# A change to a kernel

A Trainium2 kernel in Tile. Each change is traced through the code before it is run; then its result is given, and at the end why.

## The inputs

From the reference program:

~~~python
D_MODEL = 1024
BATCH = 1
SEQ = 2048
DEPTH = 1
SSD_INNER = 1024
SSD_HEADS = 16
SSD_HEAD_DIM = 64
SSD_GROUPS = 2
SSD_STATE = 128
SSD_CONV = 4
SSD_CHUNK = 128
SSD_CONV_DIM = SSD_INNER + 2 * SSD_GROUPS * SSD_STATE
CONF_WIDTH = 512
CONF_KERNEL = 31
ATTN_HEADS = 8
ATTN_KV_HEADS = 2
ATTN_HEAD_DIM = 64
ATTN_WIDTH = ATTN_HEADS * ATTN_HEAD_DIM
ATTN_KV_WIDTH = ATTN_KV_HEADS * ATTN_HEAD_DIM
WINDOW = 128
ATTN_BLOCK = 128
N_BUCKETS = 32
MAX_DISTANCE = 128
PLE_DIM = 256
MIX_WIDTH = SSD_INNER + CONF_WIDTH + ATTN_WIDTH
EPS = 1e-6
SPLIT_SIZES = (
    SSD_INNER,
    SSD_CONV_DIM,
    SSD_HEADS,
    2 * CONF_WIDTH,
    CONF_WIDTH,
    ATTN_WIDTH,
    ATTN_KV_WIDTH,
    ATTN_KV_WIDTH,
    ATTN_WIDTH,
)
IN_WIDTH = sum(SPLIT_SIZES)
kernel_name = "hybrid_ssd_conformer_swa_parallel_block"
_drawn_inputs = setup_inputs
def setup_inputs(seed: int = 0) -> dict:
    key = jax.random.key(seed)
    ks = jax.random.split(key, 24)
    f32 = jnp.float32
    nrm = lambda k, shape, scale: jax.random.normal(k, shape, f32) * scale
    dt = jnp.exp(jax.random.uniform(ks[6], (DEPTH, SSD_HEADS), f32) * (math.log(0.1) - math.log(0.001)) + math.log(0.001))
    dt_bias = dt + jnp.log(-jnp.expm1(-dt))
    return {
        "x": nrm(ks[0], (BATCH, SEQ, D_MODEL), 1.0),
        "p": nrm(ks[1], (DEPTH, BATCH, SEQ, PLE_DIM), 1.0),
        "pre_norm_w": 1.0 + nrm(ks[2], (DEPTH, D_MODEL), 0.05),
        "w_in": nrm(ks[3], (DEPTH, D_MODEL, IN_WIDTH), D_MODEL ** -0.5),
        "ssd_conv_w": nrm(ks[4], (DEPTH, SSD_CONV, SSD_CONV_DIM), SSD_CONV ** -0.5),
        "ssd_conv_b": nrm(ks[5], (DEPTH, SSD_CONV_DIM), 0.02),
        "ssd_dt_bias": dt_bias,
        "ssd_a_log": jnp.log(jax.random.uniform(ks[7], (DEPTH, SSD_HEADS), f32, 1.0, 16.0)),
        "ssd_d": 1.0 + nrm(ks[8], (DEPTH, SSD_HEADS), 0.1),
        "ssd_norm_w": 1.0 + nrm(ks[9], (DEPTH, SSD_INNER), 0.05),
        "conf_dw_w": nrm(ks[10], (DEPTH, CONF_KERNEL, CONF_WIDTH), CONF_KERNEL ** -0.5),
        "conf_dw_b": nrm(ks[11], (DEPTH, CONF_WIDTH), 0.02),
        "conf_ln_w": 1.0 + nrm(ks[12], (DEPTH, CONF_WIDTH), 0.05),
        "conf_ln_b": nrm(ks[13], (DEPTH, CONF_WIDTH), 0.02),
        "attn_sinks": nrm(ks[14], (DEPTH, ATTN_HEADS), 0.5),
        "rel_bias": nrm(ks[15], (N_BUCKETS, ATTN_HEADS), 0.1),
        "w_out": nrm(ks[16], (DEPTH, MIX_WIDTH, D_MODEL), MIX_WIDTH ** -0.5),
        "post_norm_w": 1.0 + nrm(ks[17], (DEPTH, D_MODEL), 0.05),
        "ple_proj": nrm(ks[18], (DEPTH, PLE_DIM, D_MODEL), PLE_DIM ** -0.5),
        "ple_gate": nrm(ks[19], (DEPTH, D_MODEL, D_MODEL), D_MODEL ** -0.5),
    }
def setup_inputs(seed=0):
    import zlib
    import numpy as np
    out = dict(_drawn_inputs(seed))
    spreads = {}
    factors = {'ssd_conv_b': 2.913,
     'conf_dw_b': 8.0,
     'conf_ln_w': 5.961,
     'conf_ln_b': 28.598,
     'attn_sinks': 47.797,
     'rel_bias': 30.373,
     'ssd_d': 2.991,
     'ssd_norm_w': 3.397}
    for name, (base, spread) in spreads.items():
        noise = np.random.default_rng([zlib.crc32(name.encode()), seed]).standard_normal(out[name].shape)
        drawn = base * np.exp(spread * noise) if base else spread * noise
        out[name] = __import__('jax').numpy.asarray(drawn.astype(out[name].dtype))
    for name, factor in factors.items():
        out[name] = (out[name] * factor).astype(out[name].dtype)
    return out
~~~

## The kernel

This version passes the check below. Parts that the changes do not touch are left out, as marked.

~~~python
import math
from contextlib import ExitStack
import concourse.bass as bass
import concourse.tile as tile
from concourse import mybir
from concourse._compat import with_exitstack
F32 = mybir.dt.float32
F32R = mybir.dt.float32r
I32 = mybir.dt.int32
AF = mybir.ActivationFunctionType
ALU = mybir.AluOpType
P = 128
T = 2048
D = 1024
KD = D // P
TC = 512
NCHUNK = T // TC
NB = TC // P
EPS = 1e-6
NEG = -1e30
TILES = (
    ["dt", "k", "v", "B0", "C0", "B1", "C1"]
# ... lines 23 to 30 left out
TIDX = {n: i for i, n in enumerate(TILES)}
# ... lines 32 to 50 left out
NPAR = _n
# ... lines 52 to 67 left out
):
    nc = tc.nc
    V, A, G, PE = nc.vector, nc.scalar, nc.gpsimd, nc.tensor
    const = ctx.enter_context(tc.tile_pool(name="const", bufs=1))
    dram = ctx.enter_context(tc.tile_pool(name="dram", bufs=1, space=bass.MemoryType.DRAM))
    wp = ctx.enter_context(tc.tile_pool(name="wp", bufs=1))
    psum = ctx.enter_context(tc.tile_pool(name="psum", bufs=1, space=bass.MemoryType.PSUM))
    PSB = {"pp": 3, "m": 3, "y": 2}
    def ps(tag):
        return psum.tile([P, TC], F32, tag=tag, name=f"ps_{tag}", bufs=PSB[tag])
    act = ctx.enter_context(tc.tile_pool(name="act", bufs=8))
    wk = ctx.enter_context(tc.tile_pool(name="wk", bufs=1))
    def t512(name, dtype=F32):
        return wk.tile([P, TC], dtype, tag="t", name=name, bufs=10)
    def t1024(name):
        return wk.tile([P, 2 * TC], F32, tag="t4", name=name, bufs=4)
    def pair(t):
        return t.rearrange("p (k t) -> p k t", k=2)
    def act_tiles():
        return act.tile([P, 2, TC], F32R, tag="ah", name="ah"), act.tile([P, 2, TC], F32R, tag="al", name="al")
    y_d = dram.tile([16, P, T], F32, name="y_d")
    cg_d = dram.tile([4, P, T], F32, name="cg_d")
    acs_d = dram.tile([16, T], F32, name="acs_d")
    bias_d = dram.tile([8, P, 384], F32, name="bias_d")
    h_d = dram.tile([8, P, T], F32, name="h_d")
    cst_sb = const.tile([P, 2 * P], F32, name="cst_sb")
    nc.sync.dma_start(out=cst_sb, in_=cst)
    ident = cst_sb[:, 0:P]
    tri = cst_sb[:, P:2 * P]
    par_sb = const.tile([P, NPAR], F32, name="par_sb")
    nc.sync.dma_start(out=par_sb, in_=par)
    def pc(name, i=0, n=1):
        o, w = _par[name]
        return par_sb[:, o + i:o + i + n]
    ones = const.tile([P, P], F32, name="ones")
    V.memset(ones, 1.0)
    o, w = _par["scw"]
    V.tensor_scalar(out=par_sb[:, o:o + w + 12], in0=par_sb[:, o:o + w + 12], scalar1=0.5, scalar2=None, op0=ALU.mult)
    o, w = _par["ccw"]
    V.tensor_scalar(out=par_sb[:, o:o + w], in0=par_sb[:, o:o + w], scalar1=0.5, scalar2=None, op0=ALU.mult)
    o, w = _par["lnw"]
    V.tensor_scalar(out=par_sb[:, o:o + 8], in0=par_sb[:, o:o + 8], scalar1=0.5, scalar2=None, op0=ALU.mult)
    o, w = _par["alog"]
    A.activation(par_sb[:, o:o + w], par_sb[:, o:o + w], AF.Exp)
    def rsqrt_cols(dst, src, mul, add):
        n = src.shape[1]
        v = wk.tile([P, n], F32, tag="rs_v", name="rs_v", bufs=2)
        V.tensor_scalar(out=v, in0=src, scalar1=mul, scalar2=add, op0=ALU.mult, op1=ALU.add)
        gi = wk.tile([P, n], I32, tag="rs_i", name="rs_i", bufs=2)
        V.tensor_scalar(out=gi, in0=v.bitcast(I32), scalar1=1, scalar2=None, op0=ALU.arith_shift_right)
        g = wk.tile([P, n], F32, tag="rs_g", name="rs_g", bufs=2)
        V.tensor_scalar(out=g.bitcast(I32), in0=gi, scalar1=-1.0, scalar2=float(0x5F3759DF), op0=ALU.mult, op1=ALU.add)
        t = wk.tile([P, n], F32, tag="rs_t", name="rs_t", bufs=2)
        for it in range(3):
            V.tensor_tensor(out=t, in0=g, in1=g, op=ALU.mult)
            V.scalar_tensor_tensor(out=t, in0=t, scalar=-0.5, in1=v, op0=ALU.mult, op1=ALU.mult)
            V.scalar_tensor_tensor(out=(dst if it == 2 else g), in0=t, scalar=1.5, in1=g, op0=ALU.add, op1=ALU.mult)
    def col_sums(t):
        pst = ps("m")
        for b in range(NB):
            PE.matmul(pst[:, 2 * b:2 * b + 2], lhsT=t[:, b * P:(b + 1) * P], rhs=ones[:, 0:2], start=True, stop=True)
        return pst[:, 0:2 * NB].rearrange("p (b two) -> p b two", two=2)[:, :, 0]
    def cols():
        return wk.tile([P, NB], F32, tag="cols", name="cols", bufs=4)
    def rstd_cols(ssum, mul, add):
        r = cols()
        rsqrt_cols(r, col_sums(ssum), mul, add)
        return r
    def make_row(r):
        pt = ps("m")
        PE.transpose(pt[0:NB, 0:P], r, ident)
        rt = wk.tile([NB, P], F32, tag="rt", name="rt", bufs=2)
        A.copy(rt, pt[0:NB, 0:P])
        row = dram.tile([TC], F32, tag="row", name="row", bufs=12)
        nc.scalar.dma_start(out=row.rearrange("(b t) -> b t", t=P), in_=rt)
        return row
    def load_row(row):
        rb_ = t512("rb_")
        nc.sync.dma_start(out=rb_, in_=row.partition_broadcast(P))
        return rb_
    def split(hi, lo, src):
        A.copy(hi, src)
        V.tensor_tensor(out=lo, in0=src, in1=hi.bitcast(F32), op=ALU.subtract)
    def load_w(src, nk=KD):
        st = wp.tile([P, KD, P], F32, tag="wst", name="wst", bufs=2)
        nc.sync.dma_start(out=st[:, 0:nk, :], in_=src)
        hi = wp.tile([P, KD, P], F32R, tag="whi", name="whi", bufs=5)
        lo = wp.tile([P, KD, P], F32R, tag="wlo", name="wlo", bufs=5)
        split(hi[:, 0:nk, :], lo[:, 0:nk, :], st[:, 0:nk, :])
        return hi, lo
    def mm3(out, w, acts, nk, start=True, stop=True):
        hi, lo = w
        for k in range(nk):
            ah, al = acts(k)
            PE.matmul(out, lhsT=hi[:, k, :], rhs=al, start=start and k == 0, stop=False)
            PE.matmul(out, lhsT=lo[:, k, :], rhs=ah, start=False, stop=False)
            PE.matmul(out, lhsT=hi[:, k, :], rhs=ah, start=False, stop=stop and k == nk - 1)
    pending = []
    def advance():
        for g in list(pending):
            if next(g, "end") == "end":
                pending.remove(g)
    def sumsq(tiles):
        ssum = None
        for t in tiles:
            sq = t1024("sq")
            A.activation(sq, t.rearrange("p k t -> p (k t)"), AF.Square)
            if ssum is None:
                ssum = t512("ssum")
                V.tensor_tensor(out=ssum, in0=sq[:, 0:TC], in1=sq[:, TC:2 * TC], op=ALU.add)
            else:
                for kk in range(2):
                    V.tensor_tensor(out=ssum, in0=ssum, in1=sq[:, kk * TC:(kk + 1) * TC], op=ALU.add)
        return ssum
    def load2(src, i, c, name):
        t = pair(t1024(name))
        nc.sync.dma_start(out=t, in_=src[i:i + 2, :, c * TC:(c + 1) * TC].rearrange("k p t -> p k t"))
        return t
    ring_b = {}
    def put(dst, i, src, late=False):
        if late:
            hi, lo = (ring_b["pool"].tile([P, 2, TC], F32R, tag=n, name=n) for n in ("bh", "bl"))
        else:
            hi, lo = act_tiles()
        split(hi, lo, src)
        for kk in range(2):
            dst[i + kk] = (hi[:, kk, :], lo[:, kk, :])
    srow = [{} for _ in range(NCHUNK)]
    def stats(c):
        for g in range(2):
            ssum = sumsq([load2(y_d, 4 * g + i, c, "ysd") for i in (0, 2)])
            yield
            r = rstd_cols(ssum, 1.0 / 512.0, 4.0 * EPS)
            yield
            srow[c][g] = make_row(r)
        yield
        cv = [load2(y_d, 8 + i, c, "cvo") for i in (0, 2)]
        sm = t512("csum")
        V.tensor_tensor(out=sm, in0=cv[0][:, 0, :], in1=cv[0][:, 1, :], op=ALU.add)
        for i in range(2):
            V.tensor_tensor(out=sm, in0=sm, in1=cv[1][:, i, :], op=ALU.add)
        yield
        m = cols()
        V.tensor_scalar(out=m, in0=col_sums(sm), scalar1=1.0 / 512.0, scalar2=None, op0=ALU.mult)
        yield
        srow[c]["mu"] = make_row(m)
        yield
        mu = load_row(srow[c]["mu"])
        yield
        for i in range(2):
            V.tensor_tensor(out=cv[i], in0=cv[i], in1=mu.unsqueeze(1).to_broadcast([P, 2, TC]), op=ALU.subtract)
        ssum = sumsq(cv)
        yield
        r = rstd_cols(ssum, 1.0 / 512.0, EPS)
        yield
        srow[c]["ln"] = make_row(r)
    def prep(c, ys):
        for j in (0, 2):
            put(ys, j, load2(y_d, 12 + j, c, "ya"))
        yield
        for g in range(2):
            while g and "pool" not in ring_b:
                yield
            rb_ = load_row(srow[c][g])
            for i in (0, 2):
                yt = load2(y_d, 4 * g + i, c, "ysd")
                for kk in range(2):
                    V.scalar_tensor_tensor(out=yt[:, kk, :], in0=yt[:, kk, :], scalar=pc("snw", 4 * g + i + kk), in1=rb_, op0=ALU.mult, op1=ALU.mult)
                put(ys, 4 + 4 * g + i, yt, g == 1)
            yield
        mu, rb_ = load_row(srow[c]["mu"]), load_row(srow[c]["ln"])
        for i in range(2):
            cv = load2(y_d, 8 + 2 * i, c, "cvo")
            V.tensor_tensor(out=cv, in0=cv, in1=mu.unsqueeze(1).to_broadcast([P, 2, TC]), op=ALU.subtract)
            V.tensor_tensor(out=cv, in0=cv, in1=rb_.unsqueeze(1).to_broadcast([P, 2, TC]), op=ALU.mult)
            th = pair(t1024("lth"))
            for kk in range(2):
                n = 2 * i + kk
                A.activation(th[:, kk, :], cv[:, kk, :], AF.Tanh, scale=pc("lnw", n), bias=pc("lnb", n))
                A.activation(cv[:, kk, :], cv[:, kk, :], AF.Identity, scale=pc("lnw", n), bias=pc("lnb", n))
            V.scalar_tensor_tensor(out=cv, in0=th, scalar=1.0, in1=cv, op0=ALU.add, op1=ALU.mult)
            cg = load2(cg_d, 2 * i, c, "cgl")
            V.scalar_tensor_tensor(out=cv, in0=cg, scalar=0.5, in1=cv, op0=ALU.mult, op1=ALU.mult)
            put(ys, 12 + 2 * i, cv, True)
            yield
    def post(c, o_sb, ssum):
        yield
        r = rstd_cols(ssum, 1.0 / D, EPS)
        yield
        rb_ = load_row(make_row(r))
        yield
        yield
        for i in range(4):
            xt = load2(xT, 2 * i, c, "xres")
            for kk in range(2):
                V.scalar_tensor_tensor(out=o_sb[i][:, kk, :], in0=o_sb[i][:, kk, :], scalar=pc("postw", 2 * i + kk), in1=rb_, op0=ALU.mult, op1=ALU.mult)
            V.tensor_tensor(out=xt, in0=o_sb[i], in1=xt, op=ALU.add)
            nc.sync.dma_start(out=h_d[2 * i:2 * i + 2, :, c * TC:(c + 1) * TC].rearrange("k p t -> p k t"), in_=xt)
            if i % 2:
                yield
    def prep_h(c, hs, pr):
        for k in (0, 2, 4, 6):
            put(hs, k, load2(h_d, k, c, "hf"))
        put(pr, 0, load2(pT, 0, c, "pf"), True)
        yield
    YS = [[None] * 16 for _ in range(NCHUNK)]
    HS = [([None] * KD, [None] * 2) for _ in range(NCHUNK)]
    with ExitStack() as c1:
        per = c1.enter_context(tc.tile_pool(name="per", bufs=1))
        tp = c1.enter_context(tc.tile_pool(name="tp", bufs=1))
        halS = per.tile([P, 12, 3], F32, name="halS")
        V.memset(halS, 0.0)
        halC = per.tile([P, 4, 30], F32, name="halC")
        V.memset(halC, 0.0)
        hcar = per.tile([P, 8, P], F32, name="hcar")
        V.memset(hcar, 0.0)
        hn, rows, kT, vN = {}, {}, {}, {}
        kv_tail = []
        conv_q = []
        def flush(n):
            while n > 0 and conv_q:
                if next(conv_q[0], "end") == "end":
                    conv_q.pop(0)
                else:
                    n -= 1
        def drive(gen, taps):
            for _ in gen:
                advance()
                flush(taps)
        def x_pair(c, i, tile_=None):
            x_ = pair(t1024("x2") if tile_ is None else tile_[:, 0:2 * TC])
            nc.sync.dma_start(out=x_, in_=xT[2 * i:2 * i + 2, :, c * TC:(c + 1) * TC].rearrange("k p t -> p k t"))
            return x_
        def gl_tile():
            return tp.tile([P, 30 + 2 * TC], F32, tag="gl", name="gl", bufs=2)
        def add_weighed(c, x_, i):
            hi, lo = act_tiles()
            for kk in range(2):
                w = pc("prew", 2 * i + kk)
                A.mul(hi[:, kk, :], x_[:, kk, :], w)
                V.scalar_tensor_tensor(out=lo[:, kk, :], in0=x_[:, kk, :], scalar=w, in1=hi[:, kk, :].bitcast(F32), op0=ALU.mult, op1=ALU.subtract)
                hn[c].append((hi[:, kk, :], lo[:, kk, :]))
        def sumsq_x(xs):
            ssum = t512("ssum")
            for k in range(KD):
                sq = ssum if k == 0 else t512("sq")
                A.activation(sq, xs[k // 2][:, k % 2, :], AF.Square)
                if k:
                    V.tensor_tensor(out=ssum, in0=ssum, in1=sq, op=ALU.add)
            return ssum
        def pre_stats(c):
            ss = tp.tile([P, NB], F32, tag="xss", name="xss", bufs=1)
            for b in range(NB):
                xn = t1024("xn")
                t0 = c * TC + b * P
                nc.sync.dma_start(out=xn, in_=x_nat[t0:t0 + P, :])
                A.activation(xn, xn, AF.Square, accum_out=ss[:, b:b + 1])
                if b < NB - 1:
                    yield
            r = cols()
            rsqrt_cols(r, ss, 1.0 / D, EPS)
            yield
            rows[c] = make_row(r)
        def add_pair(c, src):
            hi, lo = act_tiles()
            split(hi, lo, src)
            for kk in range(2):
                hn[c].append((hi[:, kk, :], lo[:, kk, :]))
        def pre_apply(c):
            rb_ = load_row(rows[c])
            hn[c] = []
            for i in range(4):
                x_ = x_pair(c, i, gl_tile())
                for kk in range(2):
                    V.scalar_tensor_tensor(out=x_[:, kk, :], in0=x_[:, kk, :], scalar=pc("prew", 2 * i + kk), in1=rb_, op0=ALU.mult, op1=ALU.mult)
                add_pair(c, x_)
        def proj(ws, c):
            outs = [ps("pp") for _ in ws]
            for k in range(KD):
                ah, al = hn[c][k]
                for (hi, lo), o_ in zip(ws, outs):
                    PE.matmul(o_, lhsT=hi[:, k, :], rhs=al, start=k == 0, stop=False)
                    PE.matmul(o_, lhsT=lo[:, k, :], rhs=ah, start=False, stop=False)
                    PE.matmul(o_, lhsT=hi[:, k, :], rhs=ah, start=False, stop=k == KD - 1)
                if (k + 1) * len(ws) % 4 == 0 and k < KD - 1:
                    yield
            return outs
        def wtile(name):
            return load_w(w_in[TIDX[name]])
        def dt_tile():
            st = wp.tile([P, KD, P], F32, tag="wst", name="wst", bufs=2)
            nc.sync.dma_start(out=st, in_=w_in[TIDX["dt"]])
            hi = wp.tile([P, KD, P], F32R, tag="whi", name="whi", bufs=5)
            both = wp.tile([P, KD, P], F32R, tag="wlo", name="wlo", bufs=5)
            A.copy(hi, st)
            A.copy(both, st)
            V.tensor_tensor(out=both[:, :, 16:32], in0=st[:, :, 0:16], in1=hi[:, :, 0:16].bitcast(F32), op=ALU.subtract)
            return hi, both
        def proj_dt(w, c):
            hi, both = w
            out = ps("pp")
            for k in range(KD):
                ah, al = hn[c][k]
                PE.matmul(out, lhsT=hi[:, k, :], rhs=al, start=k == 0, stop=False)
                PE.matmul(out, lhsT=both[:, k, :], rhs=ah, start=False, stop=k == KD - 1)
            return out
        def evict(out, pj, rs_):
            if rs_ is None:
                A.copy(out, pj)
            else:
                V.tensor_tensor(out=out, in0=pj, in1=rs_[0], op=ALU.mult)
        def ssd_conv(pj, ci, rs_=None):
            raw = tp.tile([P, 3 + TC], F32, tag="raw", name="raw", bufs=3)
# ... lines 381 to 391 left out
        def silu2(pj, name):
            t = t512(name)
            A.activation(t, pj, AF.Tanh, scale=0.5)
            V.scalar_tensor_tensor(out=t, in0=t, scalar=1.0, in1=pj, op0=ALU.add, op1=ALU.mult)
            return t
        def transposes(src):
            pt = ps("m")
            for b in range(NB):
                PE.transpose(pt[:, b * P:(b + 1) * P], src[:, b * P:(b + 1) * P], ident)
            return pt
        def group_tiles():
            return tuple(per.tile([P, 2 * TC], F32, tag=n, name=n, bufs=1) for n in ("Bn", "CT", "CBm"))
        def bc_front(g, p, c, wB, wC, tiles, rs_=None):
            (pB,) = yield from proj([wB], c)
            bT = ssd_conv(pB, 8 + g, rs_)
            yield
            (pC,) = yield from proj([wC], c)
            cT = ssd_conv(pC, 10 + g, rs_)
            pending.append(bc_back(p, bT, cT, *tiles))
            yield
        def bc_back(p, bT, cT, Bn, CT, CBm):
            sl = slice(p * TC, (p + 1) * TC)
            yield
# ... lines 415 to 428 left out
        def bias_tables():
            oh = t512("oh")
            nc.sync.dma_start(out=oh[0:33, 0:384], in_=onehot)
            rb = per.tile([33, 8], F32, name="rb")
# ... lines 433 to 444 left out
        def dt_back(half, p, dT, dtr, tabs):
# ... lines 446 to 453 left out
            V.tensor_tensor(
                out=dtr[:, p * NB:(p + 1) * NB, :],
                in0=pt.rearrange("p (b h) -> p b h", h=P)[:, :, 16:32],
                in1=dtr[:, p * NB:(p + 1) * NB, :],
                op=ALU.add,
            )
            if p == 0:
                return
            yield
            NH = 2 * NB * 16
            def fl(t):
                return t.rearrange("p b h -> p (b h)")
            dt, acs, eat, dec = tabs
            xr = fl(dtr)
            s1, s2, s3 = t512("sp")[:, 0:NH], t512("sp")[:, 0:NH], t512("sp")[:, 0:NH]
            V.scalar_tensor_tensor(out=s1, in0=xr, scalar=-1.0, in1=xr, op0=ALU.mult, op1=ALU.max)
            A.activation(s1, s1, AF.Exp, scale=-1.0)
            V.tensor_scalar(out=s2, in0=s1, scalar1=2.0, scalar2=None, op0=ALU.add)
            V.reciprocal(out=s2, in_=s2)
            V.tensor_tensor(out=s1, in0=s1, in1=s2, op=ALU.mult)
            V.tensor_tensor(out=s2, in0=s1, in1=s1, op=ALU.mult)
            V.tensor_scalar(out=s3, in0=s2, scalar1=1.0 / 17.0, scalar2=None, op0=ALU.mult)
            for n in (15, 13, 11, 9, 7, 5, 3):
                V.scalar_tensor_tensor(out=s3, in0=s3, scalar=1.0 / n, in1=s2, op0=ALU.add, op1=ALU.mult)
# ... lines 478 to 481 left out
            V.scalar_tensor_tensor(
                out=da,
                in0=dt,
                scalar=-1.0,
                in1=pc("alog", 0, 16).unsqueeze(1).to_broadcast([P, 2 * NB, 16]),
                op0=ALU.mult,
                op1=ALU.mult,
            )
            yield
            yield
            pm = ps("m")
            PE.matmul(pm[:, 0:NH], lhsT=tri, rhs=fl(da), start=True, stop=True)
            PE.matmul(pm[:, NH:2 * NH], lhsT=ones, rhs=fl(da), start=True, stop=True)
            A.copy(fl(acs), pm[:, 0:NH])
            A.activation(fl(eat), pm[:, NH:2 * NH], AF.Exp)
            V.tensor_tensor(out=fl(dec), in0=pm[:, NH:2 * NH], in1=fl(acs), op=ALU.subtract)
            A.activation(fl(dec), fl(dec), AF.Exp)
            yield
            pm2 = ps("m")
            PE.transpose(pm2[:, 0:P], fl(acs), ident)
            aT = t512("aT")
            A.copy(aT[:, 0:P], pm2[:, 0:P])
            for b in range(2 * NB):
                cb = half * 2 * NB + b
                nc.sync.dma_start(out=acs_d[:, cb * P:(cb + 1) * P], in_=aT[b * 16:(b + 1) * 16, 0:P])
        def v_back(c, vT):
            yield
            pt = transposes(vT)
            vN[c] = per.tile([P, TC], F32, tag="vN", name="vN", bufs=2)
            A.copy(vN[c], pt)
        def k_store(c, pk, rs_):
            ks = pk
            if rs_ is not None:
                ks = t512("ks")
                evict(ks, pk, rs_)
            kh, kl = t512("kh", F32R), t512("kl", F32R)
            split(kh, kl, ks)
            kT[c] = [per.tile([P, TC], F32R, tag=n, name=n, bufs=2) for n in ("K0", "K1")]
            for hh in range(2):
                r, o_ = slice(64 * hh, 64 * hh + 64), slice(64 - 64 * hh, 128 - 64 * hh)
                nc.sync.dma_start(out=kT[c][hh][r, :].bitcast(F32), in_=kh[r, :].bitcast(F32))
                nc.sync.dma_start(out=kT[c][hh][o_, :].bitcast(F32), in_=kl[r, :].bitcast(F32))
        def head_front(half, p, c, w0, tiles, dtr, tabs, rs_=None):
            if p == 0:
                pk, pv = yield from proj([w0["k"], w0["v"]], c)
            else:
                (pv,) = yield from proj([w0["v"]], c)
            yield
            pd = proj_dt(w0["dt"], c)
            if p == 0:
                k_store(c, pk, rs_)
            vT = t512("vT")
            evict(vT, pv, rs_)
            pending.append(v_back(c, vT))
            dT = t512("dT")
            evict(dT, pd, rs_)
            pending.append(dt_back(half, p, dT, dtr, tabs))
            yield
            if p == 0:
                w0["C0"] = wtile("C0")
            else:
                w0["k"] = wtile("k")
            yield from bc_front(0, p, c, w0["B0"], w0["C0"], tiles, rs_)
            if p == 1:
                (pk,) = yield from proj([w0["k"]], c)
                k_store(c, pk, None)
                yield
        def conf_front(j, p, c, wa, wb, wg, gl):
# ... lines 550 to 555 left out
            if p == 0:
                A.copy(gl[:, 0:30], halC[:, j, :])
            V.scalar_tensor_tensor(out=gl[:, o_:o_ + TC], in0=th, scalar=1.0, in1=pa, op0=ALU.add, op1=ALU.mult)
            if p == 1:
                A.copy(halC[:, j, :], gl[:, 2 * TC:2 * TC + 30])
                conv_q.append(conf_conv(j, c, gl))
            yield
            (pg,) = yield from proj([wg], c)
            g2 = silu2(pg, "cg2")
            nc.sync.dma_start(out=cg_d[j, :, c * TC:(c + 1) * TC], in_=g2)
            yield
        def conf_conv(j, c, gl):
            acc = tp.tile([P, 2 * TC], F32, tag="acc", name="acc", bufs=1)
            A.activation(acc, gl[:, 30:30 + 2 * TC], AF.Identity, bias=pc("ccb", j), scale=pc("ccw", j * 31 + 30))
            for k in range(30):
                V.scalar_tensor_tensor(out=acc, in0=gl[:, k:k + 2 * TC], scalar=pc("ccw", j * 31 + k), in1=acc, op0=ALU.mult, op1=ALU.add)
                if k < 29:
                    yield
            nc.sync.dma_start(out=y_d[8 + j, :, (c - 1) * TC:(c + 1) * TC], in_=acc)
            yield
        def attn_bias(j):
            bias = tp.tile([P, 2, 2 * P], F32, tag="bias", name="bias", bufs=1)
            for hh in range(2):
                src = bias_d[j + 4 * hh].rearrange("a b -> (a b)")[P - 1:P - 1 + P * 383]
                nc.sync.dma_start(out=bias[:, hh, :], in_=src.rearrange("(q s) -> q s", s=383)[:, 0:2 * P])
            return bias
        def attn_front(j, p, c, bias, wq, wg):
            (pq,) = yield from proj([wq], c)
            qh, ql = t512("qh", F32R), t512("ql", F32R)
# ... lines 585 to 595 left out
        def prev(c, i):
            if c % 2 == 0:
                return kv_tail[i]
            t = kT[c - 1][i] if i < 2 else vN[c - 1]
            return t[:, TC - P:TC]
        def keep_tail(c):
            for i in range(3):
                t = per.tile([P, P], F32 if i == 2 else F32R, name=f"tail{i}")
                A.copy(t, vN[c][:, TC - P:TC] if i == 2 else kT[c][i][:, TC - P:TC].bitcast(F32))
                kv_tail.append(t)
        def attn_back(j, c, bias, qq, ql, g2):
            S, mx, den, nm = {}, {}, {}, {}
            def small(tag):
                return tp.tile([P, 4], F32, tag=tag, name=tag, bufs=2)
            def k0_of(b):
                return P if c == 0 and b == 0 else 0
            def scores(u):
                pss = [ps("m"), ps("m")]
                S[u] = t1024("S").rearrange("p (b h s) -> p b h s", b=2, h=2)
                mx[u], den[u], nm[u] = small("mx"), small("den"), small("nm")
                for bb in range(2):
                    b = 2 * u + bb
                    for hh in range(2):
                        r = slice(64 * hh, 64 * hh + 64)
                        qs = slice(b * P, (b + 1) * P)
                        o_ = pss[hh][:, bb * 256:(bb + 1) * 256]
                        if b > 0:
                            parts = [(o_, kT[c][hh][:, (b - 1) * P:(b + 1) * P])]
                        else:
                            parts = [(o_[:, P:2 * P], kT[c][hh][:, 0:P])]
                            if c > 0:
                                parts.append((o_[:, 0:P], prev(c, hh)))
                        for out, kk in parts:
                            PE.matmul(out, lhsT=qq[hh][:, qs], rhs=kk, start=True, stop=False)
                            PE.matmul(out, lhsT=ql[r, qs], rhs=kk[r, :], start=False, stop=True)
                for bb in range(2):
                    k0 = k0_of(2 * u + bb)
                    for hh in range(2):
                        V.tensor_tensor_reduce(
                            out=S[u][:, bb, hh, k0:],
                            in0=pss[hh][:, bb * 256 + k0:(bb + 1) * 256],
                            in1=bias[:, hh, k0:],
                            scale=1.0,
                            scalar=pc("sink", j + 4 * hh),
                            op0=ALU.add,
                            op1=ALU.max,
                            accum_out=mx[u][:, bb * 2 + hh:bb * 2 + hh + 1],
                        )
            def softmax(u):
                V.tensor_scalar(out=nm[u], in0=mx[u], scalar1=-1.0, scalar2=None, op0=ALU.mult)
                es = small("es")
                so = _par["sink"][0] + j
# ... lines 648 to 719 left out
            nc.sync.dma_start(out=y_d[12 + j, :, c * TC:(c + 1) * TC], in_=g2)
        def ssd_front(q, p, c, wx, wz, tiles, tabs):
            h0 = 2 * q
            Ab = t1024("Ab")
            for hh in range(2):
                nc.sync.dma_start(out=Ab[:, hh * TC:(hh + 1) * TC], in_=acs_d[h0 + hh, c * TC:(c + 1) * TC].partition_broadcast(P))
            (px,) = yield from proj([wx], c)
            xv = ssd_conv(px, q)
            yield
            (pz,) = yield from proj([wz], c)
            z2 = silu2(pz, "z2")
            pending.append(ssd_back(q, p, c, Ab, xv, z2, tiles, tabs))
            yield
        def ssd_back(q, p, c, Ab, xv, z2, tiles, tabs):
            Bn, CT, CBm = tiles
            dt, acs, eat, dec = tabs
            h0 = 2 * q
            sl = slice(p * TC, (p + 1) * TC)
            def v4(t):
                return t.rearrange("p (b h d) -> p b h d", b=NB, h=2)
            def bc(t):
                return t[:, p * NB:(p + 1) * NB, h0:h0 + 2].unsqueeze(3).to_broadcast([P, NB, 2, 64])
            def h2(t):
                return t.rearrange("p (h l) -> p h l", h=2)
            pt = transposes(xv)
            xd = t512("xd")
            V.tensor_tensor(out=v4(xd), in0=v4(pt), in1=bc(dt), op=ALU.mult)
            xw = t512("xw")
            V.tensor_tensor(out=v4(xw), in0=v4(xd), in1=bc(dec), op=ALU.mult)
            eA = t1024("eA")
            A.activation(eA, Ab, AF.Exp)
            for hh in range(2):
                for b in range(NB):
                    o_ = hh * TC + b * P
                    V.tensor_scalar(
                        out=Ab[:, o_:o_ + P],
                        in0=Ab[:, o_:o_ + P],
                        scalar1=acs[:, p * NB + b, h0 + hh:h0 + hh + 1],
                        scalar2=0.0,
                        op0=ALU.subtract,
                        op1=ALU.min,
                    )
            A.activation(Ab, Ab, AF.Exp)
            yield
            pst = ps("m")
            for b in range(NB):
                bs = slice(b * P, (b + 1) * P)
                PE.matmul(pst[:, bs], lhsT=Bn[:, p * TC + b * P:p * TC + (b + 1) * P], rhs=xw[:, bs], start=True, stop=True)
            H = tp.tile([P, NB - 1, P], F32, tag="H", name="H", bufs=1)
            hin = [hcar[:, q, :]] + [H[:, b, :] for b in range(NB - 1)]
            def state(b):
                nxt = hin[b + 1] if b < NB - 1 else hcar[:, q, :]
                for hh in range(2):
                    d_ = slice(64 * hh, 64 * hh + 64)
                    V.scalar_tensor_tensor(
                        out=nxt[:, d_],
                        in0=hin[b][:, d_],
                        scalar=eat[:, p * NB + b, h0 + hh:h0 + hh + 1],
                        in1=pst[:, b * P + 64 * hh:b * P + 64 * hh + 64],
                        op0=ALU.mult,
                        op1=ALU.add,
                    )
            V.tensor_tensor(out=h2(eA), in0=h2(eA), in1=CT[:, sl].unsqueeze(1).to_broadcast([P, 2, TC]), op=ALU.mult)
            V.tensor_tensor(out=h2(Ab), in0=h2(Ab), in1=CBm[:, sl].unsqueeze(1).to_broadcast([P, 2, TC]), op=ALU.mult)
            for b in range(NB - 1):
                state(b)
            yield
            py = ps("y")
            for b in range(NB):
                bs = slice(b * P, (b + 1) * P)
                for hh in range(2):
                    r = slice(64 * hh, 64 * hh + 64)
                    PE.matmul(py[r, bs], lhsT=xd[:, b * P + 64 * hh:b * P + 64 * hh + 64], rhs=Ab[:, hh * TC + b * P:hh * TC + (b + 1) * P], start=True, stop=False)
                for hh in range(2):
                    r = slice(64 * hh, 64 * hh + 64)
                    PE.matmul(py[r, bs], lhsT=hin[b][:, 64 * hh:64 * hh + 64], rhs=eA[:, hh * TC + b * P:hh * TC + (b + 1) * P], start=False, stop=True)
            state(NB - 1)
            V.scalar_tensor_tensor(out=xv, in0=xv, scalar=pc("sd", q), in1=py, op0=ALU.mult, op1=ALU.add)
            V.tensor_tensor(out=xv, in0=xv, in1=z2, op=ALU.mult)
            nc.sync.dma_start(out=y_d[q, :, c * TC:(c + 1) * TC], in_=xv)
        TAPS = {"A": 3, "C": 1, "S": 2, "G": 1}
        for half in range(2):
            chunks = [2 * half, 2 * half + 1]
            gB = {}
            if half == 0:
# ... lines 805 to 807 left out
                xs += [x_pair(0, i) for i in range(1, 4)]
                w0["dt"] = dt_tile()
                w0["B0"] = wtile("B0")
                hn[0] = []
                for i in range(4):
                    add_weighed(0, xs[i], i)
                ssum = sumsq_x(xs)
                rs_ = []
            else:
                w0 = {n: dt_tile() if n == "dt" else wtile(n) for n in ("k", "v", "dt", "B0")}
                rs_ = None
            dtr = tp.tile([P, 2 * NB, 16], F32, tag="dtr", name="dtr", bufs=1)
            tabs = tuple(tp.tile([P, 2 * NB, 16], F32, tag=n, name=n, bufs=1) for n in ("dt", "acs", "eat", "dec"))
            gB[0] = group_tiles()
            front = head_front(half, 0, chunks[0], w0, gB[0], dtr, tabs, rs_)
            if half == 0:
                next(front)
                rows[0] = make_row(rstd_cols(ssum, 1.0 / D, EPS))
                rs_.append(load_row(rows[0]))
                for _ in pre_stats(1):
                    pass
                pre_apply(1)
            else:
                next(front)
                pre_apply(chunks[1])
            drive(front, 2)
            if half == 0:
                pre_apply(0)
            drive(head_front(half, 1, chunks[1], w0, gB[0], dtr, tabs), 2)
            if half == 0:
                pending.append(bias_tables())
# ... lines 839 to 871 left out
        pending[:] = [tail]
        flush(1000)
    with ExitStack() as c2:
        ring_b["pool"] = c2.enter_context(tc.tile_pool(name="ringb", bufs=4))
        op = c2.enter_context(tc.tile_pool(name="op", bufs=5))
        while pending:
            advance()
        for c in range(NCHUNK):
            ys = YS[c]
            o_sb = [None] * 4
            ssum = op.tile([P, TC], F32, tag="osum", name="osum", bufs=1)
            steps = [(dp, kg) for dp in range(4) for kg in range(4)]
            if c == 0:
                steps = [(0, 0), (0, 1), (1, 0), (1, 1), (0, 2), (0, 3), (1, 2), (1, 3)] + steps[8:]
            pjs = {}
            for n, (dp, kg) in enumerate(steps):
                if kg == 0:
                    pjs[dp] = [ps("pp" if dp % 2 else "y") for _ in range(2)]
                pj = pjs[dp]
                hi, lo = load_w(w_out[dp, kg])
                for kk in range(4):
                    yh, yl = ys[4 * kg + kk]
                    first, last = kg + kk == 0, kg == 3 and kk == 3
                    for dd in range(2):
                        i = 2 * kk + dd
                        PE.matmul(pj[dd], lhsT=hi[:, i, :], rhs=yl, start=first, stop=False)
                        PE.matmul(pj[dd], lhsT=lo[:, i, :], rhs=yh, start=False, stop=False)
                        PE.matmul(pj[dd], lhsT=hi[:, i, :], rhs=yh, start=False, stop=last)
                advance()
                if c + 1 < NCHUNK and n == 1:
                    pending.append(stats(c + 1))
                if c + 1 < NCHUNK and n == 11:
# ... lines 904 to 908 left out
                o_sb[dp] = op.tile([P, 2, TC], F32, tag="o", name="o_sb")
# ... lines 910 to 918 left out
            while len(pending) and c + 1 < NCHUNK and YS[c + 1][15] is None:
                advance()
            pending.append(post(c, o_sb, ssum))
        for c in range(NCHUNK):
            cs = slice(c * TC, (c + 1) * TC)
            hs, pr = HS[c]
            for d in range(KD):
                wg = load_w(w_gate[d])
                wl = load_w(w_ple[d], 2)
                hr = t512("hr")
                nc.sync.dma_start(out=hr, in_=h_d[d, :, cs])
                pg = ps("pp")
                mm3(pg, wg, lambda k: hs[k], KD)
                pe = ps("y")
                mm3(pe, wl, lambda k: pr[k], 2)
                gt = t512("gt")
                A.activation(gt, pg, AF.Tanh, scale=0.5)
                V.scalar_tensor_tensor(out=gt, in0=gt, scalar=1.0, in1=pe, op0=ALU.add, op1=ALU.mult)
                V.scalar_tensor_tensor(out=gt, in0=gt, scalar=0.5, in1=hr, op0=ALU.mult, op1=ALU.add)
                nc.sync.dma_start(out=outT[d, :, cs], in_=gt)
                advance()
                if d == 3 and c + 1 < NCHUNK:
                    pending.append(prep_h(c + 1, *HS[c + 1]))
def _bucket_onehot(np):
    oh = np.zeros((33, 384), np.float32)
    for i in range(384):
        dist = 255 - i
        if not 0 <= dist < 128:
            oh[32, i] = 1.0
        elif dist < 16:
            oh[dist, i] = 1.0
        else:
            oh[min(31, 16 + int(math.log(dist / 16) / math.log(8) * 16)), i] = 1.0
    return oh
def kernel(**inputs):
# ... lines 954 to 958 left out
    f = {n: np.asarray(a) for n, a in inputs.items()}
    def cols(a, n):
        return a.reshape(n, P).T
    w = f["w_in"][0]
# ... lines 963 to 985 left out
    rows = list(range(1536))
    for j in range(4):
        rows += list(range(1536 + 64 * j, 1600 + 64 * j)) + list(range(1792 + 64 * j, 1856 + 64 * j))
    rows = rows[1536:] + rows[:1536]
# ... lines 990 to 992 left out
    def rep(a):
        return np.broadcast_to(a[None, :], (P, a.shape[0]))
# ... lines 995 to 1026 left out
    for name, a in host.items():
        a = np.ascontiguousarray(a)
        arrays[f"in_{name}_dram"] = a
        args.append(nc.dram_tensor(f"in_{name}_dram", a.shape, _mybir.dt.from_np(a.dtype), kind="ExternalInput").ap())
    args.append(nc.dram_tensor("out_0_dram", (KD, P, T), _mybir.dt.from_np(np.dtype("float32")), kind="ExternalOutput").ap())
# ... lines 1032 to 1037 left out
~~~

## The check

Each version is built for the chip and then run in the instruction-level simulator with its race detector on. The run must end, and the outputs must be finite and agree with the reference within bounds. A version can fail by a data race, a semaphore race, a deadlock, NaN or inf, wrong values, a read of memory that it has not written, or a refusal by the build. The simulator fills memory that was never written with NaN and refuses most reads of bytes that still belong to an earlier tile. Tile gives a tile its slot at its first write; tiles of one tag take their slots in the order in which the code first writes them, while other ready work may be reordered; a deadlock over slots is found when the kernel is built. The race detector takes semaphore waits and drains, with what follows from them, as order. Queue order serves between TensorE's matmuls and transposes, except in the row-tile case below; on another engine it does not order a compute instruction's write after an earlier compute instruction's read, whatever the distance. It also counts as data races, when nothing orders them, two engines on one PSUM bank and 32-partition quadrant, reads included; two matmuls from different row tiles of one tiling mode into one bank and quadrant; and two Pool instructions in which different Q7 cores both read or both write the same 16 partitions, the cores being counted from each operand's start partition. A wait on an engine's compute instruction covers its earlier compute instructions. Most reads of SBUF or PSUM bytes last written under another tensor's name are refused, padding included.

## Change 1, to the kernel above

~~~diff
--- before.py
+++ after.py
@@ -72,7 +72,7 @@
     dram = ctx.enter_context(tc.tile_pool(name="dram", bufs=1, space=bass.MemoryType.DRAM))
     wp = ctx.enter_context(tc.tile_pool(name="wp", bufs=1))
     psum = ctx.enter_context(tc.tile_pool(name="psum", bufs=1, space=bass.MemoryType.PSUM))
-    PSB = {"pp": 3, "m": 3, "y": 2}
+    PSB = {"pp": 5, "m": 2, "y": 1}
     def ps(tag):
         return psum.tile([P, TC], F32, tag=tag, name=f"ps_{tag}", bufs=PSB[tag])
     act = ctx.enter_context(tc.tile_pool(name="act", bufs=8))
@@ -122,27 +122,31 @@
             V.tensor_tensor(out=t, in0=g, in1=g, op=ALU.mult)
             V.scalar_tensor_tensor(out=t, in0=t, scalar=-0.5, in1=v, op0=ALU.mult, op1=ALU.mult)
             V.scalar_tensor_tensor(out=(dst if it == 2 else g), in0=t, scalar=1.5, in1=g, op0=ALU.add, op1=ALU.mult)
-    def col_sums(t):
+    def col_sums(*ts):
         pst = ps("m")
-        for b in range(NB):
-            PE.matmul(pst[:, 2 * b:2 * b + 2], lhsT=t[:, b * P:(b + 1) * P], rhs=ones[:, 0:2], start=True, stop=True)
-        return pst[:, 0:2 * NB].rearrange("p (b two) -> p b two", two=2)[:, :, 0]
-    def cols():
-        return wk.tile([P, NB], F32, tag="cols", name="cols", bufs=4)
+        for i, t in enumerate(ts):
+            for b in range(NB):
+                o_ = 2 * (i * NB + b)
+                PE.matmul(pst[:, o_:o_ + 2], lhsT=t[:, b * P:(b + 1) * P], rhs=ones[:, 0:2], start=True, stop=True)
+        return pst[:, 0:2 * NB * len(ts)].rearrange("p (b two) -> p b two", two=2)[:, :, 0]
+    def cols(n=1):
+        return wk.tile([P, n * NB], F32, tag="cols", name="cols", bufs=4)
     def rstd_cols(ssum, mul, add):
         r = cols()
         rsqrt_cols(r, col_sums(ssum), mul, add)
         return r
     def make_row(r):
+        n = r.shape[1]
         pt = ps("m")
-        PE.transpose(pt[0:NB, 0:P], r, ident)
-        rt = wk.tile([NB, P], F32, tag="rt", name="rt", bufs=2)
-        A.copy(rt, pt[0:NB, 0:P])
-        row = dram.tile([TC], F32, tag="row", name="row", bufs=12)
-        nc.scalar.dma_start(out=row.rearrange("(b t) -> b t", t=P), in_=rt)
-        return row
-    def load_row(row):
-        rb_ = t512("rb_")
+        PE.transpose(pt[0:n, 0:P], r, ident)
+        rt = wk.tile([n, P], F32, tag="rt", name="rt", bufs=2)
+        A.copy(rt, pt[0:n, 0:P])
+        row = dram.tile([n // NB, TC], F32, tag=f"row{n}", name="row", bufs=12 if n == NB else NCHUNK)
+        nc.scalar.dma_start(out=row.rearrange("i (b t) -> (i b) t", t=P), in_=rt)
+        return [row[i, :] for i in range(n // NB)]
+    def load_row(row, rb_=None):
+        if rb_ is None:
+            rb_ = t512("rb_")
         nc.sync.dma_start(out=rb_, in_=row.partition_broadcast(P))
         return rb_
     def split(hi, lo, src):
@@ -194,23 +198,23 @@
             dst[i + kk] = (hi[:, kk, :], lo[:, kk, :])
     srow = [{} for _ in range(NCHUNK)]
     def stats(c):
+        sums = []
         for g in range(2):
-            ssum = sumsq([load2(y_d, 4 * g + i, c, "ysd") for i in (0, 2)])
-            yield
-            r = rstd_cols(ssum, 1.0 / 512.0, 4.0 * EPS)
-            yield
-            srow[c][g] = make_row(r)
-        yield
+            sums.append(sumsq([load2(y_d, 4 * g + i, c, "ysd") for i in (0, 2)]))
+            yield
         cv = [load2(y_d, 8 + i, c, "cvo") for i in (0, 2)]
         sm = t512("csum")
         V.tensor_tensor(out=sm, in0=cv[0][:, 0, :], in1=cv[0][:, 1, :], op=ALU.add)
         for i in range(2):
             V.tensor_tensor(out=sm, in0=sm, in1=cv[1][:, i, :], op=ALU.add)
         yield
-        m = cols()
-        V.tensor_scalar(out=m, in0=col_sums(sm), scalar1=1.0 / 512.0, scalar2=None, op0=ALU.mult)
-        yield
-        srow[c]["mu"] = make_row(m)
+        r = cols(3)
+        pst = col_sums(*sums, sm)
+        rsqrt_cols(r[:, 0:2 * NB], pst[:, 0:2 * NB], 1.0 / 512.0, 4.0 * EPS)
+        V.tensor_scalar(out=r[:, 2 * NB:3 * NB], in0=pst[:, 2 * NB:3 * NB], scalar1=1.0 / 512.0, scalar2=None, op0=ALU.mult)
+        yield
+        yield
+        srow[c][0], srow[c][1], srow[c]["mu"] = make_row(r)
         yield
         mu = load_row(srow[c]["mu"])
         yield
@@ -218,9 +222,11 @@
             V.tensor_tensor(out=cv[i], in0=cv[i], in1=mu.unsqueeze(1).to_broadcast([P, 2, TC]), op=ALU.subtract)
         ssum = sumsq(cv)
         yield
+        yield
         r = rstd_cols(ssum, 1.0 / 512.0, EPS)
         yield
-        srow[c]["ln"] = make_row(r)
+        yield
+        (srow[c]["ln"],) = make_row(r)
     def prep(c, ys):
         for j in (0, 2):
             put(ys, j, load2(y_d, 12 + j, c, "ya"))
@@ -254,7 +260,9 @@
         yield
         r = rstd_cols(ssum, 1.0 / D, EPS)
         yield
-        rb_ = load_row(make_row(r))
+        yield
+        (row,) = make_row(r)
+        rb_ = load_row(row)
         yield
         yield
         for i in range(4):
@@ -300,6 +308,8 @@
             return x_
         def gl_tile():
             return tp.tile([P, 30 + 2 * TC], F32, tag="gl", name="gl", bufs=2)
+        def acc_tile():
+            return tp.tile([P, 2 * TC], F32, tag="acc", name="acc", bufs=1)
         def add_weighed(c, x_, i):
             hi, lo = act_tiles()
             for kk in range(2):
@@ -327,14 +337,15 @@
             r = cols()
             rsqrt_cols(r, ss, 1.0 / D, EPS)
             yield
-            rows[c] = make_row(r)
+            (rows[c],) = make_row(r)
         def add_pair(c, src):
             hi, lo = act_tiles()
             split(hi, lo, src)
             for kk in range(2):
                 hn[c].append((hi[:, kk, :], lo[:, kk, :]))
         def pre_apply(c):
-            rb_ = load_row(rows[c])
+            flush(1000)
+            rb_ = load_row(rows[c], acc_tile()[:, 0:TC])
             hn[c] = []
             for i in range(4):
                 x_ = x_pair(c, i, gl_tile())
@@ -565,7 +576,7 @@
             nc.sync.dma_start(out=cg_d[j, :, c * TC:(c + 1) * TC], in_=g2)
             yield
         def conf_conv(j, c, gl):
-            acc = tp.tile([P, 2 * TC], F32, tag="acc", name="acc", bufs=1)
+            acc = acc_tile()
             A.activation(acc, gl[:, 30:30 + 2 * TC], AF.Identity, bias=pc("ccb", j), scale=pc("ccw", j * 31 + 30))
             for k in range(30):
                 V.scalar_tensor_tensor(out=acc, in0=gl[:, k:k + 2 * TC], scalar=pc("ccw", j * 31 + k), in1=acc, op0=ALU.mult, op1=ALU.add)
@@ -613,9 +624,9 @@
                 pss = [ps("m"), ps("m")]
                 S[u] = t1024("S").rearrange("p (b h s) -> p b h s", b=2, h=2)
                 mx[u], den[u], nm[u] = small("mx"), small("den"), small("nm")
-                for bb in range(2):
-                    b = 2 * u + bb
-                    for hh in range(2):
+                for hh in range(2):
+                    for bb in range(2):
+                        b = 2 * u + bb
                         r = slice(64 * hh, 64 * hh + 64)
                         qs = slice(b * P, (b + 1) * P)
                         o_ = pss[hh][:, bb * 256:(bb + 1) * 256]
@@ -628,9 +639,9 @@
                         for out, kk in parts:
                             PE.matmul(out, lhsT=qq[hh][:, qs], rhs=kk, start=True, stop=False)
                             PE.matmul(out, lhsT=ql[r, qs], rhs=kk[r, :], start=False, stop=True)
-                for bb in range(2):
-                    k0 = k0_of(2 * u + bb)
-                    for hh in range(2):
+                for hh in range(2):
+                    for bb in range(2):
+                        k0 = k0_of(2 * u + bb)
                         V.tensor_tensor_reduce(
                             out=S[u][:, bb, hh, k0:],
                             in0=pss[hh][:, bb * 256 + k0:(bb + 1) * 256],
@@ -751,15 +762,8 @@
             for hh in range(2):
                 for b in range(NB):
                     o_ = hh * TC + b * P
-                    V.tensor_scalar(
-                        out=Ab[:, o_:o_ + P],
-                        in0=Ab[:, o_:o_ + P],
-                        scalar1=acs[:, p * NB + b, h0 + hh:h0 + hh + 1],
-                        scalar2=0.0,
-                        op0=ALU.subtract,
-                        op1=ALU.min,
-                    )
-            A.activation(Ab, Ab, AF.Exp)
+                    A.activation(Ab[:, o_:o_ + P], Ab[:, o_:o_ + P], AF.Relu, scale=-1.0, bias=acs[:, p * NB + b, h0 + hh:h0 + hh + 1])
+            A.activation(Ab, Ab, AF.Exp, scale=-1.0)
             yield
             pst = ps("m")
             for b in range(NB):
@@ -822,7 +826,7 @@
             front = head_front(half, 0, chunks[0], w0, gB[0], dtr, tabs, rs_)
             if half == 0:
                 next(front)
-                rows[0] = make_row(rstd_cols(ssum, 1.0 / D, EPS))
+                (rows[0],) = make_row(rstd_cols(ssum, 1.0 / D, EPS))
                 rs_.append(load_row(rows[0]))
                 for _ in pre_stats(1):
                     pass
@@ -880,13 +884,12 @@
             ys = YS[c]
             o_sb = [None] * 4
             ssum = op.tile([P, TC], F32, tag="osum", name="osum", bufs=1)
-            steps = [(dp, kg) for dp in range(4) for kg in range(4)]
-            if c == 0:
-                steps = [(0, 0), (0, 1), (1, 0), (1, 1), (0, 2), (0, 3), (1, 2), (1, 3)] + steps[8:]
+            steps = [(0, 0), (0, 1), (1, 0), (1, 1), (0, 2), (0, 3), (1, 2), (1, 3)]
+            steps += [(dp, kg) for dp in (2, 3) for kg in range(4)]
             pjs = {}
             for n, (dp, kg) in enumerate(steps):
                 if kg == 0:
-                    pjs[dp] = [ps("pp" if dp % 2 else "y") for _ in range(2)]
+                    pjs[dp] = [ps("pp") for _ in range(2)]
                 pj = pjs[dp]
                 hi, lo = load_w(w_out[dp, kg])
                 for kk in range(4):
@@ -929,7 +932,7 @@
                 nc.sync.dma_start(out=hr, in_=h_d[d, :, cs])
                 pg = ps("pp")
                 mm3(pg, wg, lambda k: hs[k], KD)
-                pe = ps("y")
+                pe = ps("pp")
                 mm3(pe, wl, lambda k: pr[k], 2)
                 gt = t512("gt")
                 A.activation(gt, pg, AF.Tanh, scale=0.5)
~~~

### Trace

1. The hunks, in order.
- `PSB`: pp 3→5, m 3→2, y 2→1; the total stays at 8 banks.
- `col_sums(*ts)`: up to three sources into one "m" tile, columns 0..23; `cols(n)` gives [P, n*NB] under tag "cols".
- `make_row`: n = 4 or 12 columns; `rt` becomes [n, P]; the DRAM `row` becomes [n//NB, TC] under tag `row4` or `row12`, bufs 12 or 4; it returns a list. `load_row` takes an optional destination.
- `stats`: the two group sums are held, one 12-column tile replaces three, and yields are moved.
- `post`, `pre_stats`, first-half code: list unpacking; one extra yield in `post`.
- `acc_tile`, `pre_apply`: `flush(1000)`, and the row is loaded into the "acc" slot (bufs 1).
- `scores`: loops swapped to hh outer.
- `ssd_back`: the DVE subtract/min becomes ScalarE Relu with a bias, and Exp with scale -1.
- Phase 2: the interleaved step order for all c, all `pjs` from "pp"; phase 3: `pe` from "pp".

2. PSUM space: 5+2+1 = 8 tiles of [P, 512] fp32, 2 KiB each, which fills 8 banks exactly. It fits.

3. Does any code hold more than two "m" tiles? `scores` takes `pss = [ps("m"), ps("m")]`, two slots, and both are read by `tensor_tensor_reduce` inside the same call. `transposes`, `col_sums` and `make_row` take one each. `dt_back`: `pm` is consumed before `pm2` is first written. In `ssd_back`, `pt` is consumed before the yield; `pst` is written after the first yield, read by `state(0..2)`, and read again by `state(NB - 1)` after a second yield. So `pst` is held over a yield.

4. During that yield another pending generator may write "m" tiles. If it is `scores`, it needs two slots while `pst` holds one. Writing order: `pst` (slot 0), then pss[0] (slot 1), then pss[1], which waits for whichever of the two slots comes free first; slot 0 waits for the last read of `pst` by `state(3)`. `state(3)` needs hin[3], from `state(2)`, already traced. It also overwrites `hcar`, after the matmuls into `py` that read hin[0]. Those matmuls sit on the PE queue after the pss[1] matmuls if `scores` is traced in between. Is PE order fixed across these? "Other ready work may be reordered": the scheduler is priority-driven, and the `py` matmuls have their own inputs, so with pss[1] unable to take a slot they can be issued first. Their "y" slot depends on the previous `py`, read by the final `scalar_tensor_tensor`, or on other "y" users in left-out lines.

5. With the same-tag rule, does a blocked pss[1] block anything needed for `state(3)`? `state(3)` needs the `py` matmuls, and these need the "y" slot and `xd`, `Ab`, `eA`, `hin`, the last four allocated already; none of it writes a new "m" tile. In `scores`, hh is now the outer loop, so pss[0] is filled whole and its reduces can run without pss[1], in matmul order. The loop swap serves this: with the old order pss[1]'s first matmul precedes pss[0]'s second half. No cycle over "m" is formed by the printed lines.

6. Whether attention and SSD generators coincide is decided in left-out lines; step 5 holds either way. `attn_back`'s remaining "m" or "y" use is left out. The one "y" slot: if an attention `ps("y")` is held over a yield while `ssd_back` writes `py`, `py` waits for its reader. A cycle would need that reader to wait for an "m" slot held by `pst`: attention "y" tile filled by matmuls of transposed scores, these transposes through "m". Two "m" slots exist and `pst` takes one, so one remains for single tiles. Only a two-tile demand that must be met at once would close a cycle, and no printed line shows one.

7. "pp" in phase 1: `proj` takes up to three tiles by `len(ws)`, and `proj_dt` one; `pk` and `pv` are still live when `pd` is written, so three with 5 available.

8. Phase 2 "pp": order of first writes is dp 0 (2), dp 1 (2), dp 2 (2), dp 3 (2). At step n=2, dp 1 starts while dp 0 is open: four slots. dp 0 closes at n=5 (0,3), dp 1 at n=7, dp 2 starts at n=8. Five slots: dp 2's first tile takes the fifth, its second takes a dp 0 slot, released by an eviction in the left-out lines after (0,3). That eviction's inputs do not rest on dp 2. dp 3 begins at n=12 with dp 1's slots free. The eviction code is keyed by dp and kg presumably; the passing code already used this order for c = 0, through the same loop body.

9. The act ring: does the interleaved order for c≥1 fit how `ys` is released? ys pairs are put in order 0,2,4,6,8,... : `put(ys, j)` for 0..3, then 4..7, then late ones 8..15. kg 0 and 1 use ys 0..7 (act "ah": four pairs), kg 2,3 use ys 8..15 (ring_b: four pairs of bufs 4). With c≥1 order, ys 0..7 are last read at dp 3 kg 1 (n=13), as before; ys 8..15 last read at n=15, same as before. First read of ys 8 moves from n=2 to n=4, later. So slot lifetimes end as in the old order.

10. The weights: `load_w` is called per step, in step order, with `whi` bufs 5; each is dead after its step. Closed.

11. Phase 3: `pg` and `pe` alternate in "pp", two per d, five slots; `gt` reads both. Meanwhile `post` uses "m" only.

12. `stats` timing. Appended at n == 1 of chunk c for c+1. Calls: n=2 is the first advance: y0; n=3 y1; n=4 cv, sm; n=5 `r`; n=6 empty; n=7 `make_row`; n=8 `mu` load; n=9 subtract and sumsq; n=10 empty; n=11 `r`; n=12 empty; n=13 `ln` row and end. Old yields: two per g plus one, six, then cv, m, mu row, load, subtract, r, end: ln in call 12 (y0,r,row each g: calls 1,2,3(sum g1 after row),4,5, 6 cv, 7 m, 8 row, 9 mu, 10 subtract, 11 r, 12 ln). New: calls 1,2 sums, 3 cv, 4 r, 5 nothing, 6 rows, 7 mu, 8 subtract, 9 nothing, 10 r, 11 nothing, 12 ln. Twelve both times. The prep pushed near n == 11 (left out) reads `srow[c][0]` at its second call at the earliest; rows were set in call 6.

13. `srow[c]["ln"]` is read in prep's fourth call; if prep is pushed at n=11 after `advance()`, its first call is n=12, its fourth n=15, and `ln` exists by n=13. No KeyError.

14. t1024 "t4", bufs 4: the stats cv tiles (2) now live from call 3 to 8, earlier cv from call 6 to 10. Sumsq takes ysd and sq, two loads plus sq, before cv. While cv holds two, `sq` takes one in call 8. Other users, `post`'s `xres` and prep's, take one or two in passing: `xres` is released by its store. Slots are taken in code order, and cv waits on `mu`: `make_row(r)`, needing the "m" slots, `rs_*`, `cols` and `rt`, none "t4". But a "t4" tile traced between cv and its consumer waits for two slots remaining, each freed by itself. Likely no cycle.

15. t512 "t", bufs 10: two ssums live plus `csum`, `mu`, `rb_`; at most three held over yields where one was. `post` holds `rb_` over two yields, prep holds `mu` and `rb_` within a call. Sum under 10 in phase 2. At the end of phase 1, what is in `tail` (left out) is run with `while pending`.

16. `rt` and `rs_*` tags now mix widths [4]/[12] and [4]/[8]; slots are sized to the maximum. A smaller `rt` of n=4 partitions is written whole before reading. `cols(3)` r: 0..7 from `rsqrt_cols`, 8..11 from the `tensor_scalar`; the transpose reads all 12. `pst` is a strided PSUM view of 12 columns; shape[1]=12 after the slice of axis 2. Row indices: i*4+b, so rows 0,1,2 are g0, g1, mu. Right.

17. DRAM rows: row4 uses one per pre_stats (4), rows[0], ln (4), post (4), with bufs 12. row12 has 4 for 4 chunks. The sliced `row[i, :]` broadcasts as a 512 vector.

18. `pre_apply` with `flush(1000)`: does the `gl` tile or `acc` cycle? `conv_q` is drained, so the old acc store is traced before the new acc write. In half 0, `conv_q` is empty at both `pre_apply(1)` and `pre_apply(0)`. `rb_` lies in acc columns 0..511 and is read by the four iterations before the next `conf_conv` acquires the slot, later in code. For half 1, `pre_apply(chunks[1])` after `next(front)`, and chunk 2's call left out: same argument. Flushing earlier only advances conv work whose `gl` is complete, since it is appended after both halves are written.

19. Relu algebra: relu(acs − Ab) = −min(Ab − acs, 0); Exp with scale −1 gives exp(min(Ab − acs, 0)). Equal. The bias is a [P,1] SBUF operand, as the Trainium skill allows for ACTIVATE (ScalarE page). `eA` reads Ab before the overwrite, both on ScalarE, with Tile ordering the write after the read. In-place use is element by element, as in `A.activation(Ab, Ab, AF.Exp)`.

20. Scores swap: each region gets its own start matmul then accumulation, pairs stay adjacent, so the next `first_mm` in the bank clears bits only after the pair is done, as the Trainium skill's PSUM page requires. The row tile differs between qq (128 rows) and ql (64 rows) as before; the hh=0 pairs now run consecutively into one bank with ql always on rows 0..63, then hh=1 on 64..127. Within one `pss` tile the 64-row matmuls all start on the same row, so two distinct 64-row tiles never meet there.

21. Weighing: the riskiest point is "m" at two slots with `pst` held over a yield beside `scores`, closed by `state(3)` needing no new "m" tile and by hh outermost; the one-slot "y" rests partly on unseen mix code. The forecast is a pass, with deadlock the likeliest failure.

Verdict before the run: it passes the check (chance of passing: 77 in 100).

### Result

The version passed the check.

## Why change 1 passed

A near version produced NaN or inf:

~~~text
NonfiniteError: dt.float32@Ab_1272_set:[[1024, 128], [1, 128]]_acted has 97 nonfinite elements, 0.592041015625%
~~~

From that version to this one (the hunks that bear on the fault; 10 others are left out):

~~~diff
--- before.py
+++ after.py
@@ -497,13 +504,11 @@
             PE.matmul(pm[:, 0:NH], lhsT=tri, rhs=fl(da), start=True, stop=True)
             PE.matmul(pm[:, NH:2 * NH], lhsT=ones, rhs=fl(da), start=True, stop=True)
-            acs = t512("acs")[:, 0:NH]
-            A.copy(acs, pm[:, 0:NH])
-            A.mul(fl(nacs), pm[:, 0:NH], -1.0)
+            A.copy(fl(acs), pm[:, 0:NH])
             A.activation(fl(eat), pm[:, NH:2 * NH], AF.Exp)
-            V.tensor_tensor(out=fl(dec), in0=pm[:, NH:2 * NH], in1=acs, op=ALU.subtract)
+            V.tensor_tensor(out=fl(dec), in0=pm[:, NH:2 * NH], in1=fl(acs), op=ALU.subtract)
             A.activation(fl(dec), fl(dec), AF.Exp)
             yield
             pm2 = ps("m")
-            PE.transpose(pm2[:, 0:P], acs, ident)
+            PE.transpose(pm2[:, 0:P], fl(acs), ident)
             aT = t512("aT")
             A.copy(aT[:, 0:P], pm2[:, 0:P])
@@ -739,5 +744,5 @@
         def ssd_back(q, p, c, Ab, xv, z2, tiles, tabs):
             Bn, CT, CBm = tiles
-            dt, nacs, eat, dec = tabs
+            dt, acs, eat, dec = tabs
             h0 = 2 * q
             sl = slice(p * TC, (p + 1) * TC)
@@ -758,5 +763,6 @@
                 for b in range(NB):
                     o_ = hh * TC + b * P
-                    A.activation(Ab[:, o_:o_ + P], Ab[:, o_:o_ + P], AF.Exp, bias=nacs[:, p * NB + b, h0 + hh:h0 + hh + 1])
+                    A.activation(Ab[:, o_:o_ + P], Ab[:, o_:o_ + P], AF.Relu, scale=-1.0, bias=acs[:, p * NB + b, h0 + hh:h0 + hh + 1])
+            A.activation(Ab, Ab, AF.Exp, scale=-1.0)
             yield
             pst = ps("m")
@@ -779,5 +785,5 @@
                     )
             V.tensor_tensor(out=h2(eA), in0=h2(eA), in1=CT[:, sl].unsqueeze(1).to_broadcast([P, 2, TC]), op=ALU.mult)
-            V.scalar_tensor_tensor(out=h2(Ab), in0=h2(Ab), scalar=1.0, in1=CBm[:, sl].unsqueeze(1).to_broadcast([P, 2, TC]), op0=ALU.min, op1=ALU.mult)
+            V.tensor_tensor(out=h2(Ab), in0=h2(Ab), in1=CBm[:, sl].unsqueeze(1).to_broadcast([P, 2, TC]), op=ALU.mult)
             for b in range(NB - 1):
                 state(b)
~~~

The sharpest numeric risk sits in `ssd_back`. For each 128-column block the exponent is the running sum at the column's step (`Ab`) minus that at the partition's step (`acs`), and this sum falls over the steps, because `da` is dt times minus exp(alog). Entries on the unwanted side of the diagonal are therefore positive and can exceed what fp32 exp can hold. The new code clamps first: `AF.Relu, scale=-1.0, bias=acs[...]` gives max(acs − Ab, 0), and `A.activation(Ab, Ab, AF.Exp, scale=-1.0)` then sees a non-positive argument, so the result is at most about 1.

The near version ran `AF.Exp` with `bias=nacs[...]` on the unclamped difference and clamped only afterwards, with `scalar=1.0` and `op0=ALU.min` on the vector engine. Its message names `Ab`, an access of 128 rows with stride 1024 and 128 columns, which is one `Ab[:, o_:o_ + P]` block; 97 of 16384 elements is 0.592 percent. The later minimum would turn +inf into 1, but the check refuses inf on the way, so clamping late fails it.

The deciding rule is the check's finite-values rule, seen in the message. Before the change the same order was kept by `op1=ALU.min` ahead of the Exp.

The trace in hindsight. Step 19 decided it: its algebra gives exp(min(Ab − acs, 0)), though it never says that this bound prevents overflow, and step 21 ranked the PSUM slots above it. Step 17 is false: "one per pre_stats (4), rows[0]" counts chunk 0 twice. `rows[0]` comes from `rstd_cols`, and the only printed call is `pre_stats(1)`, so at most 3 for chunks 1 to 3 and 12 in all, likely, with the other calls left out. Step 15 is false where it says "prep holds `mu` and `rb_` within a call": the loop `for i in range(2)` yields after its first pass and the second pass reads both again, so they are held over a yield. `post` likewise holds `rb_` over three yields, not two, since its loop yields after i = 1. In step 12 "two per g plus one, six" is a miscount, because these are five yields; its list of calls, with `ln` in call 12, is right. In step 7 "up to three tiles" has no printed support, since no printed call of `proj` passes more than two weights. Steps 6, 8 and 13 rested partly on left-out lines, and step 15's "Sum under 10" was an estimate. The pass settles the "m", "y" and "pp" slot doubts for the build; it settles nothing about the chip.

To carry over. When a clamp and an exponential change places or engines, check the largest argument that the exponential itself receives, the masked-out entries included, since a clamp after it leaves inf in the intermediate tile.
